# A change to a kernel

A Trainium2 kernel in raw Bass. Each change is traced through the code before it is run; then its result is given, and at the end why.

## The inputs

From the reference program:

~~~python
D_MODEL = 1024
BATCH = 1
SEQ = 2048
DEPTH = 1
PLE_DIM = 256
HEAD_DIM = 64
DIFF_HEADS = 4
DIFF_QK = 2 * HEAD_DIM
DIFF_V = 2 * HEAD_DIM
DIFF_WIDTH = DIFF_HEADS * DIFF_V
DIL_HEADS = 8
DIL_WIDTH = DIL_HEADS * HEAD_DIM
DIL_PATTERNS = ((128, 1), (512, 4), (2048, 16))
MIX_WIDTH = DIFF_WIDTH + DIL_WIDTH
Q_BLOCK = 128
NORM_EPS = 1e-6
MASK_VALUE = -1e30
IN_SPLIT_SIZES = (
    DIFF_HEADS * DIFF_QK,
    DIFF_HEADS * DIFF_QK,
    DIFF_WIDTH,
    DIL_WIDTH,
    DIL_WIDTH,
    DIL_WIDTH,
    MIX_WIDTH,
)
IN_WIDTH = sum(IN_SPLIT_SIZES)
IN_SPLIT_IDX = tuple(int(v) for v in np.cumsum(IN_SPLIT_SIZES)[:-1])
N_MIXERS = 4
EPS = 1e-6
NEG = -1e30
BIG = 1e30
T5_BUCKETS = 32
T5_MAX_DIST = 128
ATTN_HEADS = 16
HEAD_DIM_2 = D_MODEL // ATTN_HEADS
KV_HEADS = 4
GQA = ATTN_HEADS // KV_HEADS
SWA_WINDOW = 128
RWKV_HEAD = 64
RWKV_HEADS = D_MODEL // RWKV_HEAD
RWKV_LORA_W = 64
RWKV_LORA_A = 64
RWKV_GN_EPS = 64e-5
NSA_CMP_LEN = 32
NSA_CMP_STRIDE = 16
LRU_C = 8.0
def setup_inputs(seed=0):
    out = dict(first_inputs(seed))
    for name, value in second_inputs(seed + 1).items():
        if name != "x":
            out[name + "_2"] = value
    return out
def setup_inputs(seed=0):
    import zlib
    import numpy as np
    out = dict(_drawn_inputs(seed))
    spreads = {}
    factors = {'mix_norm_g': 4.568,
     'diff_q_norm_g': 8.0,
     'diff_k_norm_g': 8.0,
     'lambda_q1': 7.343,
     'lambda_k2': 8.0,
     'diff_sub_norm_g': 8.0,
     'dil_q_norm_g': 8.0,
     'dil_k_norm_g': 8.0,
     'ple_norm_g': 200.0,
     'norm_g_2': 6.755,
     'a_sinks_2': 64.0}
    for name, (base, spread) in spreads.items():
        noise = np.random.default_rng([zlib.crc32(name.encode()), seed]).standard_normal(out[name].shape)
        drawn = base * np.exp(spread * noise) if base else spread * noise
        out[name] = __import__('jax').numpy.asarray(drawn.astype(out[name].dtype))
    for name, factor in factors.items():
        out[name] = (out[name] * factor).astype(out[name].dtype)
    return out
~~~

## The kernel

This version passes the check below. Parts that the changes do not touch are left out, as marked.

~~~python
import math
from contextlib import ExitStack
import numpy as np
import concourse.bass as bass
from concourse import mybir
ALU = mybir.AluOpType
ACT = mybir.ActivationFunctionType
F32 = mybir.dt.float32
F32R = mybir.dt.float32r
BF16 = mybir.dt.bfloat16
AX_X = mybir.AxisListType.X
P = 128
S = 2048
D = 1024
KT = D // P
NT = S // P
HD = 64
BANK = 512
# ... lines 19 to 22 left out
Q_HEADS = 16
KV_HEADS = 4
# ... lines 25 to 42 left out
    def sems(self, name, n):
        return [self.sem(f"{name}{i}") for i in range(n)]
# ... lines 45 to 122 left out
        for half in range(2):
# ... lines 124 to 129 left out
SWA_PAIRS = [((6, "silu_cols"), (7, "silu_cols")), ((4, "split"), (0, "split_scaled")),
# ... lines 131 to 133 left out
FORMS = 7
# ... lines 135 to 146 left out
        self.x_loaded = ph.sems("x_loaded", 8)
# ... lines 148 to 151 left out
    def slot(self, t):
        return self.x_first[:, t % 4] if t % 8 < 4 else self.x_second[:, t % 4]
    def place(self, n):
        return self.w_raw[:, :, 4 * (n % 2):4 * (n % 2) + 4, (n // 2) * P:(n // 2 + 1) * P]
    def raw(self, which, ts):
        slots = (self.x_first, self.x_second)[which // 2]
        return slots.rearrange("p t (k n) -> p k t n", n=P)[:, 4 * (which % 2):4 * (which % 2) + 4, ts]
# ... lines 159 to 176 left out
def first_projection(nc, c, x, gain, w, outputs, next_loads, lasting, qk):
    PAIRS_IN_ALL = 2 * len(IN_PAIRS)
    PLAIN = 8
    PRODUCTS = PLAIN + FORMS * (PAIRS_IN_ALL - 1)
    FINALS = 2 * QUAD_OUT * PAIRS_IN_ALL
    RING = 3
    ROOMS = 4
    FIRST_TILES = NT // 2
    PLACE_OF_FORM = (0, 1, 0, 2, 1, 0, 3)
# ... lines 186 to 217 left out
    def wait_all_stored(eng, upto=FINALS):
# ... lines 219 to 265 left out
        early = [m] if m < PRODUCTS and not (m >= PLAIN and form_of(m) == 2) else []
# ... lines 267 to 270 left out
        form = form_of(n)
        return 14 * (pair_of(n) - 1) + (0, 0, 2, 4, 6, 8, 12)[form] + (2 * j + 1 if form == 5 else j + 1)
    stored = lasting.sems("p_stored", ROOMS)
    with Phase(nc, "p") as ph:
        ident, heads2, eps = c["ident"], c["heads2"], c["eps"]
        inputs = StrassenInputs(ph, ph, x, w, IN_PAIRS, c["carry"])
# ... lines 277 to 283 left out
        u_b = ph.sb("u_b", [P, 2, BANK])
# ... lines 285 to 299 left out
        raw_by_dve = ph.sem("raw_by_dve")
        t1_made = ph.sem("t1_made")
        t3_made = ph.sem("t3_made")
        t4_made = ph.sem("t4_made")
# ... lines 304 to 465 left out
        def _(act):
            def make_x_hi(m):
                g, form, place = pair_of(m), form_of(m), x_place(m)
                if g >= 1 and form in SUM_OF_FORM:
                    wait_summed(act, g, SUM_OF_FORM[form])
                else:
                    inputs.wait_w(act, g, place)
                if m >= RING:
                    act.wait_ge(acc_full, 2 * (m - RING) + 2)
                act.activation(x_hi[:, m % RING], inputs.place(place), ACT.Copy).then_inc(x_hi_made, 1)
# ... lines 476 to 492 left out
            def scale_rows(t):
                act.wait_ge(inverted, t + 1)
                act.activation(inputs.slot(t), inputs.slot(t), ACT.Copy, scale=inv[:, t:t + 1]).then_inc(normed, 1)
            def make_t2_hi(half, n):
                act.wait_ge(t4_made if half else t2_made, 4 * half + n + 1)
                if half == 1:
                    act.wait_ge(acc_full, 2 * (first_of(len(IN_PAIRS) - 1) + 2) + 2)
                act.activation(y_at(y_hi, 2, n), t2_of(half, n), ACT.Copy).then_inc(y_hi_made, 1)
# ... lines 501 to 503 left out
            def make_y_hi(half, form):
# ... lines 505 to 657 left out
        def _(dve):
# ... lines 659 to 672 left out
            def keep_raw(t):
                dve.wait_ge(turned, t + 1)
                dve.wait_ge(inputs.gain_t_loaded, 16)
                dve.tensor_tensor(inputs.slot(t).rearrange("p (k n) -> p k n", n=P),
                                  turn_bank(t).rearrange("p a (b n) -> p (a b) n", n=P),
                                  gain_t[:, :].unsqueeze(2).to_broadcast([P, KT, P]), ALU.mult).then_inc(raw_by_dve, 1)
# ... lines 679 to 684 left out
            def sum_t1(ts):
                dve.tensor_tensor(y_raw(2, ts), y_raw(2, ts), y_raw(0, ts), ALU.subtract).then_inc(t1_made, 1)
            def sum_t2(half, n):
                dve.wait_ge(t1_made, 1 + half)
                dve.wait_ge(y_lo_made, (5, 14)[half] + n * half)
                dve.tensor_tensor(t2_of(half, n), y_raw(3, n), y_raw(2, n), ALU.subtract).then_inc(t2_made, 1)
            def sum_t3_t4(half, n):
                dve.wait_ge(t2_made, 4 * half + n + 1)
                dve.tensor_tensor(y_raw(0, n), t2_of(half, n), y_raw(0, n), ALU.subtract).then_inc(t3_made, 1)
                dve.tensor_tensor(y_raw(1, n), y_raw(1, n), t2_of(half, n), ALU.subtract).then_inc(t4_made, 1)
            def make_t2_lo(half, n):
                dve.wait_ge(y_hi_made, (5, 14)[half] + n + 1)
                dve.tensor_tensor(y_at(y_lo, 2, n), t2_of(half, n), y_at(y_hi, 2, n).bitcast(F32), ALU.subtract)\
                   .then_inc(y_lo_made, 1)
            def make_y_lo(half, form):
                dve.wait_ge(y_hi_made, y_need[half][form])
                dve.tensor_tensor(y_at(y_lo, form, ALL), y_raw(RAW_OF_FORM[form], ALL),
                                  y_at(y_hi, form, ALL).bitcast(F32), ALU.subtract).then_inc(y_lo_made, 1)
# ... lines 703 to 706 left out
            def add_parts(n, j):
# ... lines 708 to 804 left out
        def _(pe):
            def transposes(t):
                pe.wait_ge(normed, t + 1)
                if t >= 4:
                    pe.wait_ge(raw_by_dve, (1, 5, 6, 7)[t - 4])
                out = turn_bank(t)
                for kt in range(KT):
                    mm = pe.transpose(out[:, kt // 4, (kt % 4) * P:(kt % 4 + 1) * P],
                                      inputs.slot(t)[:, kt * P:(kt + 1) * P], ident[:, :])
                mm.then_inc(turned, 1)
# ... lines 815 to 841 left out
            for n in range(PRODUCTS):
                g, form = pair_of(n), form_of(n)
                for j in range(2):
# ... lines 845 to 871 left out
                    if j == 1 and row_at(n - 1) is not None:
                        turn_rows(n - 1, 1)
            if norm_at(PRODUCTS - 1) is not None:
                sum_squares(PRODUCTS - 1)
            if row_at(PRODUCTS - 1) is not None:
# ... lines 877 to 890 stand in the diff
    RING = 3
    READY = inputs.READY
    PLACE_OF_FORM = (0, 1, 0, 2, 1, 0, 3)
# ... lines 894 to 916 left out
    def x_ops_at(n):
        late = [n + RING - 1] if n >= FORMS and n % FORMS == 0 else []
        early = [n + RING] if n + RING < PRODUCTS and n % FORMS != FORMS - 1 else []
# ... lines 920 to 926 left out
        before = QUAD_OUT * g + i
# ... lines 928 to 938 left out
    stored = lasting.sems("s_stored", 2)
# ... lines 940 to 942 left out
    with Phase(nc, "s") as ph:
# ... lines 944 to 950 left out
        u_b = ph.sb("u_b", [P, 2, BANK])
        out_lo = ph.sb("out_lo", [P, 2, BANK])
        t2 = ph.sb("t2", [P, 2, 4, P])
# ... lines 954 to 959 left out
        raw_by_dve = ph.sem("raw_by_dve")
        t1_made = ph.sem("t1_made")
        t3_made = ph.sem("t3_made")
        t4_made = ph.sem("t4_made")
# ... lines 964 to 975 left out
        staged = ph.sems("staged", 2)
        block = ph.block()
        y_raw = inputs.raw
        def y_at(part, form, ts):
            return part[:, form].rearrange("p k (t n) -> p k t n", n=P)[:, :, ts]
        def turn_bank(t):
            first = 2 * ((t - READY) % 2)
# ... lines 983 to 985 left out
        RAW_OF_FORM = {0: 0, 1: 1, 3: 2, 4: 3, 5: 0, 6: 1}
        ALL = slice(0, 4)
# ... lines 988 to 994 stand in the diff
                c_half, t_half = SIDE_OF_FINAL[i]
                for j in range(2):
# ... lines 997 to 1001 left out
                    if kind in SPLITS:
                        outputs.store_part(sp, kind, col, k, 1, out_lo[:, j], stored[j])
                    else:
                        outputs.store(sp, kind, col, k, out_hi[:, j], stored[j])
            for n in range(PRODUCTS):
# ... lines 1007 to 1018 left out
                if n == LAST_GROUP + handed.KEYS + 1:
                    sp.wait_ge(acc_full, 2 * n)
                    handed.load_keys(sp, 0)
                if n == PRODUCTS - 1:
                    sp.wait_ge(x_lo_made, PRODUCTS)
                    handed.load_w(sp, handed.READY, next_inputs.w_t)
        @block.gpsimd
        def _(pool):
            rest = inv[:, READY:NT]
# ... lines 1028 to 1033 stand in the diff
                    pool.wait_ge(x_lo_made, FORMS * g + form + 4)
                    inputs.load_w(pool, g + 1, (2, 1, 0, 3)[form])
                if n in x_loads_at:
# ... lines 1037 to 1040 left out
            for n in range(handed.READY):
                handed.make_w_lo(pool, n)
        @block.scalar
        def _(act):
            def make_x_hi(m):
                g, form = m // FORMS, m % FORMS
                place = PLACE_OF_FORM[form]
                if form in SUM_OF_FORM:
                    wait_summed(act, g, SUM_OF_FORM[form])
                else:
                    inputs.wait_w(act, g, place)
                if m >= RING:
                    act.wait_ge(acc_full, 2 * (m - RING) + 2)
                act.activation(x_hi[:, m % RING], inputs.place(place), ACT.Copy).then_inc(x_hi_made, 1)
            def make_first_hi(half):
                act.wait_ge(inputs.first_kept, 2 * READY)
                kts = slice(2 * half, 2 * half + 2)
                act.activation(y_at(y_hi, 0, ALL)[:, kts], y_raw(0, ALL)[:, kts], ACT.Copy).then_inc(y_hi_made, 1)
            def scale_rows(t):
                act.wait_ge(inverted, 1)
                inputs.wait_x(act, t)
                act.activation(inputs.slot(t), inputs.slot(t), ACT.Copy, scale=inv[:, t:t + 1]).then_inc(normed, 1)
            def make_t2_hi(half, n):
                act.wait_ge(t2_made, 2 * half + n + 1)
                if half == 1:
                    act.wait_ge(acc_full, 2 * (SECOND - FORMS + 2) + 2)
                act.activation(y_at(y_hi, 2, part_of(half, n)), t2_at(half, n), ACT.Copy).then_inc(y_hi_made, 1)
            def make_y_hi(half, form):
                if half == 1:
                    act.wait_ge(acc_full, 2 * (SECOND - FORMS + form) + 2)
                if form in (0, 1) and half == 1:
                    act.wait_ge(raw_by_dve, NT - READY)
# ... lines 1073 to 1082 stand in the diff
            def keep_p1(g, j):
                act.wait_ge(acc_full, 2 * FORMS * g + j + 1)
                if g >= 1:
                    act.wait_ge(summed, sums(g - 1, 6, j))
                act.activation(u_a[:, j], bank_of(FORMS * g, j), ACT.Copy, scale=scale_of(g, j)).then_inc(p1_kept, 1)
            def finish(g, i, j):
# ... lines 1089 to 1092 left out
                act.wait_ge(stored[j], emptied(g, i, j))
                if kind == "silu_cols":
                    act.activation(out_hi[:, j], out_lo[:, j], ACT.Silu).then_inc(staged[j], 1)
                    if (g, i, j) == (*LAST, 1):
                        c_half, t_half = SIDE_OF_FINAL[i]
                        act.wait_ge(staged[j], QUAD_OUT * g + i + 1)
                        outputs.store(act, kind, SWA_PAIRS[g % len(SWA_PAIRS)][j][0],
                                      4 * c_half + 2 * (g // len(SWA_PAIRS)) + t_half, out_hi[:, j], stored[j])
                else:
# ... lines 1102 to 1104 left out
                    outputs.store_part(act, kind, SWA_PAIRS[g % len(SWA_PAIRS)][j][0],
                                       4 * c_half + 2 * (g // len(SWA_PAIRS)) + t_half, 0, out_hi[:, j], stored[j])
            make_first_hi(0)
            make_x_hi(0)
# ... lines 1109 to 1124 stand in the diff
                if n in weights_at:
                    used_up = weights_at[n]
                    act.wait_ge(acc_full, 2 * (LAST_GROUP + used_up) + 2)
                    for block in range(2 * used_up, 2 * used_up + 2):
                        handed.make_w_hi(act, block)
                for j in range(2):
                    if form == 0:
# ... lines 1132 to 1138 stand in the diff
                if n in scales_at:
                    scale_rows(scales_at[n])
                if n in t2_steps:
                    make_t2_hi(1, t2_steps[n])
                elif n in split_at:
                    make_y_hi(1, split_at[n])
        @block.vector
        def _(dve):
# ... lines 1147 to 1150 left out
            def sum_s1(g):
                for n in (2, 3):
                    inputs.wait_w(dve, g, n)
                dve.tensor_tensor(inputs.place(2), inputs.place(2), inputs.place(3), ALU.add).then_inc(x_summed, 1)
            def sum_s2(g):
                wait_summed(dve, g, 1)
                dve.wait_ge(x_lo_made, FORMS * g + 1)
                dve.tensor_tensor(inputs.place(0), inputs.place(2), inputs.place(0), ALU.subtract).then_inc(x_summed, 1)
            def sum_s4(g):
                wait_summed(dve, g, 2)
                dve.wait_ge(x_lo_made, FORMS * g + 2)
                dve.tensor_tensor(inputs.place(1), inputs.place(1), inputs.place(0), ALU.subtract).then_inc(x_summed, 1)
            def sum_s3(g):
                wait_summed(dve, g, 3)
                dve.wait_ge(x_lo_made, FORMS * g + 3)
                dve.tensor_tensor(inputs.place(0), inputs.place(3), inputs.place(0), ALU.subtract).then_inc(x_summed, 1)
# ... lines 1167 to 1171 left out
            def keep_raw(t):
                dve.wait_ge(turned, t - READY + 1)
                dve.wait_ge(inputs.gain_t_loaded, 16)
                dve.tensor_tensor(inputs.slot(t).rearrange("p (k n) -> p k n", n=P),
                                  turn_bank(t).rearrange("p a (b n) -> p (a b) n", n=P),
                                  gain_t[:, :].unsqueeze(2).to_broadcast([P, KT, P]), ALU.mult).then_inc(raw_by_dve, 1)
            def sum_t1(ts):
                dve.tensor_tensor(y_raw(2, ts), y_raw(2, ts), y_raw(0, ts), ALU.subtract).then_inc(t1_made, 1)
# ... lines 1180 to 1190 stand in the diff
                   .then_inc(t2_made, 1)
            def sum_t3_t4(half, n):
                part = part_of(half, n)
                dve.wait_ge(t2_made, 2 * half + n + 1)
                dve.wait_ge(y_lo_made, y_need[half][1])
                dve.tensor_tensor(y_raw(0, part), t2_at(half, n), y_raw(0, part), ALU.subtract).then_inc(t3_made, 1)
                dve.tensor_tensor(y_raw(1, part), y_raw(1, part), t2_at(half, n), ALU.subtract).then_inc(t4_made, 1)
            def make_t2_lo(half, n):
                dve.wait_ge(y_hi_made, y_need[half][1] + n + 1)
                part = part_of(half, n)
                dve.tensor_tensor(y_at(y_lo, 2, part), t2_at(half, n), y_at(y_hi, 2, part).bitcast(F32), ALU.subtract)\
                   .then_inc(y_lo_made, 1)
            def make_y_lo(half, form):
                dve.wait_ge(y_hi_made, y_need[half][form])
                dve.tensor_tensor(y_at(y_lo, form, ALL), y_raw(RAW_OF_FORM[form], ALL),
                                  y_at(y_hi, form, ALL).bitcast(F32), ALU.subtract).then_inc(y_lo_made, 1)
            def add_parts(n, j):
# ... lines 1208 to 1212 left out
                    dve.wait_ge(summed, sums(g, form - 1, j))
                else:
# ... lines 1215 to 1220 stand in the diff
                if form == 5:
                    dve.scalar_tensor_tensor(out=u_a[:, j], in0=bank_of(n, j), scalar=scale_of(g, j), in1=u_a[:, j],
                                             op0=ALU.mult, op1=ALU.add).then_inc(summed, 1)
# ... lines 1224 to 1228 left out
            def keep_rows(g, i, j):
                r = row_no[g, i, j]
                dve.wait_ge(row_turned, r + 1)
                dve.wait_ge(stored[j], emptied(g, i, j))
# ... lines 1233 to 1235 left out
            make_first_lo(1)
            make_y_lo(0, 1)
# ... lines 1238 to 1257 stand in the diff
                g, form = n // FORMS, n % FORMS
                for j in range(2):
# ... lines 1260 to 1270 stand in the diff
                for m in x_ops_at(n):
                    make_x_lo(m)
# ... lines 1273 to 1280 left out
                if n == 21:
                    dve.wait_ge(raw_by_dve, NT - READY)
# ... lines 1283 to 1290 left out
        def _(pe):
            def transposes(t):
                pe.wait_ge(normed, t - READY + 1)
                if t >= READY + 2:
                    pe.wait_ge(raw_by_dve, t - READY - 1)
                out = turn_bank(t)
                for kt in range(KT):
                    mm = pe.transpose(out[:, kt // 4, (kt % 4) * P:(kt % 4 + 1) * P],
                                      inputs.slot(t)[:, kt * P:(kt + 1) * P], ident[:, :])
                mm.then_inc(turned, 1)
# ... lines 1301 to 1310 left out
            for n in range(PRODUCTS):
                g, form = n // FORMS, n % FORMS
                half = g // len(SWA_PAIRS)
                for j in range(2):
# ... lines 1315 to 1322 left out
                    for kt in range(4):
                        if n == 0 and j == 0 and kt % 2 == 0:
                            pe.wait_ge(y_lo_made, kt // 2 + 1)
                        for m, (x_part, y_part) in enumerate(((x_hi, y_hi), (x_hi, y_lo), (x_lo, y_hi))):
# ... lines 1327 to 1334 stand in the diff
                        for side in range(2):
                            if kind_of((n - 1) // FORMS, side) == "rows":
# ... lines 1337 to 1342 left out
class DiffInputs:
    QUAD = 4 * P
    QUADS = S // QUAD
    def __init__(self, ph, cols, carry):
# ... lines 1347 to 1350 left out
        self.q_loaded = ph.sems("diff_q_loaded", 2)
# ... lines 1352 to 1361 left out
        for half in range(2):
# ... lines 1363 to 1376 left out
        self.raw = carry[:, 0:4].rearrange("p (a b) n -> p a (b n)", a=2)
# ... lines 1378 to 1415 left out
def diff_attention(nc, c, inputs, wait_z_stored, lambdas, cols, rows, a_rows, a_sums, a_squares, bias, lasting):
# ... lines 1417 to 1427 left out
    with Phase(nc, "d") as ph:
# ... lines 1429 to 1448 left out
        turn = ph.banks("turn", 2)
# ... lines 1450 to 1737 left out
            def transposes(m, group):
                wait_mixed(pe, m, group)
                wait_turn_free(pe, m, group)
                for b in range(8):
                    kt = 8 * group + b
                    for side in range(2):
                        at = slice(side * HD, (side + 1) * HD)
                        mm = pe.transpose(turn[:, side, b * HD:(b + 1) * HD], e[at, m % 3, 0, kt * P:(kt + 1) * P],
                                          ident[at, at])
                mm.then_inc(turned, 1)
# ... lines 1748 to 1795 left out
def dilated_attention(nc, c, wait_a_stored, cols, rows, o_parts, bias, w_next, a_sums, a_squares, root, lasting,
# ... lines 1797 to 1807 left out
    SLOTS = 16
# ... lines 1809 to 1829 left out
    stored = lasting.sems("o_stored", SLOTS)
# ... lines 1831 to 1833 left out
    with Phase(nc, "l") as ph:
        ident = c["ident"]
        raw, raw_loaded = bias.raw, bias.raw_loaded
# ... lines 1837 to 1847 left out
        turn = ph.banks("turn", 2)
# ... lines 1849 to 2177 left out
def over_tiles(eng, body, head=0, between=None):
# ... lines 2179 to 2187 left out
def over_quads(eng, body, head=0):
# ... lines 2189 to 2191 left out
        for slot in range(4):
            body(4 * turn + slot, 2 * turn + slot // 2, slot % 2, True, turn, slot)
    for slot in range(4):
        t = NT - 4 + slot
        body(t, t // 2, t % 2, t + 1 < NT, NT // 4 - 1, slot)
class CarriedWeights:
    def __init__(self, ph, name, matrix, carry):
        self.src = matrix.rearrange("(kt p) n -> kt p n", p=P)
        self.raw = carry
        self.loaded = ph.sem(f"{name}_loaded")
    def load(self, sp, kt):
        sp.dma_start(self.raw[:, kt], self.src[kt]).then_inc(self.loaded, 16)
class MergeInputs:
# ... lines 2205 to 2212 left out
    def load(self, sp):
        sp.dma_start(self.a[:, :], self.a_src).then_inc(self.a_loaded, 16)
        sp.dma_start(self.z[:, :], self.z_src).then_inc(self.z_loaded, 16)
        sp.dma_start(self.gain[:, 0:1], column(self.gain_src), allow_slow_non_contiguous=True).then_inc(self.gain_loaded, 16)
class SplitWeights:
    def __init__(self, ph, carried, extra=None):
# ... lines 2219 to 2227 left out
    def make_lo(self, eng, kts):
        for kt in kts:
            which = kt % 2
            eng.wait_ge(self.hi_made, kt + 1)
            eng.tensor_tensor(self.lo[:, kt], self.carried.raw[:, kt], self.hi[:, kt].bitcast(F32), ALU.subtract)\
               .then_inc(self.lo_made[which], 1)
# ... lines 2234 to 2240 left out
def merge_and_project(nc, c, wait_o_stored, first_in, x, w_mine, w_next, a_rows, root, o_parts, z1, x2, sq_sums, t5_table,
# ... lines 2242 to 2245 left out
    x2_t = x2.rearrange("(t p) d -> t p d", p=P)
    a_t = a_rows.rearrange("(t p) n -> t p n", p=P)
    o_t = [o.rearrange("(t p) a b -> t p (a b)", p=P) for o in o_parts]
    AHEAD = 3
    FIRST = 3
    stored = lasting.sems("x2_stored", AHEAD)
# ... lines 2252 to 2254 left out
    with Phase(nc, "m") as ph:
# ... lines 2256 to 2259 left out
        xt = ph.sb("xt", [P, AHEAD, D])
# ... lines 2261 to 2275 left out
        turn = ph.banks("turn", 2)
# ... lines 2277 to 2281 left out
        x_loaded = ph.sems("x_loaded", AHEAD)
# ... lines 2283 to 2296 left out
        added = ph.sem("added")
# ... lines 2298 to 2386 left out
        def make_y_lo(eng, t, half):
            at = slice(4 * half, 4 * half + 4)
            eng.wait_ge(y_hi_made, y_part(t, half))
            eng.tensor_tensor(y_lo[:, t % 2, at], y[:, at], y_hi[:, t % 2, at].bitcast(F32), ALU.subtract)\
                .then_inc(y_lo_made, 1)
# ... lines 2392 to 2408 left out
        def _(act):
# ... lines 2410 to 2412 left out
            def make_y_hi(t, half):
                at = slice(4 * half, 4 * half + 4)
                if t >= 2:
                    act.wait_ge(projected, t - 1)
                act.wait_ge((a_gated, b_gated)[half], t + 1)
                act.activation(y_hi[:, t % 2, at], y[:, at], ACT.Copy).then_inc(y_hi_made, 1)
# ... lines 2419 to 2445 left out
        def _(dve):
            def weigh_top(t):
                par = t % AHEAD
# ... lines 2449 to 2457 left out
            def weigh_rest(t):
                par = t % AHEAD
# ... lines 2460 to 2618 left out
class GateInputs:
    AHEAD = 4
    ROOTED_FIRST = 12
    def __init__(self, ph, x2, emb, norm_gain, xt):
        self.x2_t = x2.rearrange("(t p) d -> t p d", p=P)
        self.emb_t = emb.rearrange("(t p) d -> t p d", p=P)
        self.norm_gain = norm_gain
        self.xt = xt
        self.et = ph.sb("et", [P, self.AHEAD, emb.shape[1]])
        self.gain_all = ph.sb("gain_all", [P, D])
        self.inv = ph.sb("inv", [P, NT])
        self.half_down = ph.sb("half_down", [P, 1])
        self.root_step = ph.sem("root_step")
# ... lines 2632 to 2640 stand in the diff
        own = self.inv[:, at]
        if part == 0:
            pool.memset(self.half_down[:, :], -0.5).then_inc(self.root_step, 1)
        pool.tensor_scalar(own, sq_sums[:, at], 1.0 / D, EPS, ALU.mult, ALU.add).then_inc(self.root_step, 1)
        pool.wait_ge(self.root_step, 2 + part)
        pool.tensor_tensor(own, own, self.half_down[:, 0:1].to_broadcast([P, at.stop - at.start]), ALU.pow)\
# ... lines 2647 to 2657 stand in the diff
        p_raw = ph.sb("p_raw", [P, ET, D])
        p_hi = ph.sb("p_hi", [P, ET, D], F32R)
        p_lo = ph.sb("p_lo", [P, ET, D], F32R)
        xt, et, gain_all, inv = early.xt, early.et, early.gain_all, early.inv
        x_loaded, gain_loaded = early.x_loaded, early.gain_loaded
        new = ph.sb("new", [P, 2, D])
# ... lines 2664 to 2668 left out
        turn = ph.banks("turn", 3)
# ... lines 2670 to 2683 left out
        multiplied = ph.sem("multiplied")
        added = ph.sem("added")
# ... lines 2686 to 2699 stand in the diff
                sp.dma_start(p_raw[:, kt], p_t[kt]).then_inc(p_loaded, 16)
            wait_x2_stored(sp)
            for t in range(NT):
# ... lines 2703 to 2709 stand in the diff
                    for n in (0, 1, 2, 3):
                        swa_inputs.load_w(sp, 0, n)
                    sp.dma_start(next_gain[:, :], row_on_all(swa_gain, P)).then_inc(next_gain_loaded, 16)
                    swa_inputs.load_gain_t(sp, swa_gain)
# ... lines 2714 to 2725 stand in the diff
            first = swa_inputs.inv[:, 0:swa_inputs.READY]
            pool.memset(swa_inputs.half_down[:, :], -0.5).then_inc(next_set, 1)
            pool.wait_ge(squared, swa_inputs.READY)
            pool.tensor_scalar(first, sq_sums3[:, 0:swa_inputs.READY], 1.0 / D, EPS, ALU.mult, ALU.add).then_inc(next_set, 1)
            pool.wait_ge(next_set, 2)
            pool.tensor_tensor(first, first, swa_inputs.half_down[:, 0:1].to_broadcast([P, swa_inputs.READY]), ALU.pow)\
                .then_inc(next_rooted, 1)
        @block.scalar
        def _(act):
# ... lines 2735 to 2742 left out
            act.activation(p_hi[:, :], p_raw[:, :], ACT.Copy).then_inc(p_hi_made, 1)
# ... lines 2744 to 2748 left out
            def body(t, i, par, more):
# ... lines 2750 to 2759 left out
                act.wait_ge(added, t + 1)
                own = sq_sums3[:, t:t + 1] if isinstance(t, int) else sq_sums3[:, bass.ds(t, 1)]
                act.activation(sig[:, :], new[:, par], ACT.Square, accum_out=own).then_inc(squared, 1)
            def body_of_quad(t, i, par, more, turn, slot):
                body(t, i, par, more)
            over_quads(act, body_of_quad, head=1)
        @block.vector
        def _(dve):
            dve.wait_ge(gain_loaded, 16)
            dve.wait_ge(early.rooted, 1)
            def norm(t, turn, slot):
# ... lines 2771 to 2777 stand in the diff
                dve.tensor_tensor(h_lo[:, par], turn[:, :].rearrange("p a (b n) -> p (a b) n", n=P)[:, 0:KT + ET],
                                  h_hi[:, par].bitcast(F32), ALU.subtract).then_inc(lo_made, 1)
            norm(0, 0, 0)
            w.make_lo(dve, range(0, 2))
            make_lo(0, 0, 0)
            w.make_lo(dve, range(2, KT))
            dve.wait_ge(early.rooted, 2)
            wait_x2_stored(dve)
# ... lines 2786 to 2820 stand in the diff
                        dve.wait_ge(swa_inputs.w_loaded[n], 32)
                    dve.tensor_tensor(swa_inputs.place(2), swa_inputs.place(2), swa_inputs.place(3), ALU.add)\
                       .then_inc(swa_inputs.first_summed, 1)
            over_quads(dve, body, head=1)
        @block.tensor
        def _(pe):
            g_hi, g_lo = w.hi, w.lo
            def transposes(t, slot):
                pe.wait_ge(normed, t + 1)
                pe.wait_ge(lo_made, t)
                for k in range(KT + ET):
                    src = h[:, k * P:(k + 1) * P] if k < KT else et[:, slot, (k - KT) * P:(k - KT + 1) * P]
                    mm = pe.transpose(turn[:, k // 4, (k % 4) * P:(k % 4 + 1) * P], src, ident[:, :])
                mm.then_inc(turned, 1)
# ... lines 2835 to 2846 left out
            def turn_next(t, point):
                n = next_half(t, point)
                if n is not None:
                    pe.wait_ge(swa_inputs.first_normed, n // 2 + 1)
                    if n >= 1:
                        pe.wait_ge(swa_inputs.first_kept, n)
# ... lines 2853 to 2856 left out
            def body(t, i, par, more, turn, slot):
# ... lines 2858 to 2861 left out
                project(t, gate, par, 0, (g_hi, g_lo), range(3, 5), KT)
                if more:
                    transposes(t + 1, (slot + 1) % 4)
                turn_next(t, 1)
                project(t, gate, par, 0, (g_hi, g_lo), range(5, KT), KT).then_inc(gated, 1)
                turn_next(t, 2)
                pe.wait_ge(multiplied, t)
# ... lines 2869 to 2874 stand in the diff
    log = np.log(np.maximum(dist, 1).astype(np.float32) / np.float32(exact)) / np.float32(math.log(P / exact))
    large = np.minimum(exact + (log * np.float32(BUCKETS - exact)).astype(np.int32), BUCKETS - 1)
# ... lines 2877 to 2936 left out
class HandedOver:
    READY = 4
# ... lines 2939 to 2953 left out
        form = (0, 1, 5, 6)[n // 2]
# ... lines 2955 to 2958 left out
        for half in range(2):
# ... lines 2960 to 2967 left out
        for half in range(2):
# ... lines 2969 to 2972 left out
def window_and_project(nc, c, inputs, handed, wait_gates_stored, v2, z2, x3, final_gain, result):
# ... lines 2974 to 2979 left out
    with Phase(nc, "w") as ph:
# ... lines 2981 to 3003 left out
        unused, gain_all, xt = inputs.tokens[:, 0], inputs.tokens[:, 1], inputs.tokens[:, 2:4]
# ... lines 3005 to 3007 left out
        turn = ph.banks("turn", 2)
# ... lines 3009 to 3012 left out
        x_loaded = ph.sems("x_loaded", 2)
# ... lines 3014 to 3032 left out
        added = ph.sem("added")
# ... lines 3034 to 3038 left out
        stored = ph.sems("stored", 2)
# ... lines 3040 to 3093 left out
        def _(pool):
            def make_y_lo(hh):
                t, at = hh // 2, slice(4 * (hh % 2), 4 * (hh % 2) + 4)
                pool.wait_ge(y_hi_made, hh + 1)
                pool.tensor_tensor(y_lo[:, t % 2, at], y[:, at], y_hi[:, t % 2, at].bitcast(F32), ALU.subtract)\
                    .then_inc(y_lo_made, 1)
# ... lines 3100 to 3143 left out
        def _(act):
# ... lines 3145 to 3163 left out
            def make_y_hi(hh):
                t, at = hh // 2, slice(4 * (hh % 2), 4 * (hh % 2) + 4)
                act.wait_ge(gated, hh + 1)
                if t >= 2:
                    act.wait_ge(projected, 2 * (t - 1))
                act.activation(y_hi[:, t % 2, at], y[:, at], ACT.Copy).then_inc(y_hi_made, 1)
# ... lines 3170 to 3190 left out
        def _(dve):
# ... lines 3192 to 3231 left out
            def norm(m):
# ... lines 3233 to 3244 left out
            def add(t, n):
# ... lines 3246 to 3250 left out
            def scale(t):
# ... lines 3252 to 3359 left out
def build(nc, a, choice, result):
# ... lines 3361 to 3366 left out
    x2, x3 = scratch("x2", S, D), scratch("x3", S, D)
    q2, k2 = scratch("q2", NT, P, Q_HEADS, P), scratch("k2", NT, HD, 2, KV_HEADS, P)
    v2, z2 = scratch("v2", S, KV_HEADS * HD), scratch("z2", NT, P, KT, P)
    by_distance = scratch("by_distance", Q_HEADS, SPREAD)
    tables = scratch("tables", P, Q_HEADS, WIN)
    with Phase(nc, "k") as ph:
        c = constants(nc, ph)
        w_merge = CarriedWeights(ph, "w_merge", a["w_out"], c["carry"])
        w_gate = CarriedWeights(ph, "w_gate", a["w_ple_gate"], c["carry"])
# ... lines 3376 to 3381 left out
        sq_sums = ph.sb("sq_sums", [P, NT])
# ... lines 3383 to 3385 left out
        sq_sums3 = ph.sb("sq_sums3", [P, NT])
        with Phase(nc, "b") as held:
            bias = DilatedBias(held, c["carry"])
            wait_a_stored = diff_attention(nc, c, diff_inputs, wait_z_stored, [a[f"lambda_{n}"] for n in ("q1", "k1", "q2", "k2")], cols, rows, a_rows, a_sums,
# ... lines 3390 to 3395 left out
        with Phase(nc, "j") as swa_held:
            swa_inputs = SwaInputs(swa_held, ph, x3, a["a_w_in_2"], SWA_PAIRS, c["carry"])
            with Phase(nc, "e") as held:
                early = GateInputs(held, x2, a["p"], a["ple_norm_g"], swa_inputs.x_second)
# ... lines 3400 to 3411 stand in the diff
            swa_held.clear()
        ph.clear()
# ... lines 3414 to 3431 left out
~~~

## The check

Each version is built for the chip and then run in the instruction-level simulator with its race detector on. The run must end, and the outputs must be finite and agree with the reference within bounds. A version can fail by a data race, a semaphore race, a deadlock, NaN or inf, wrong values, a read of memory that it has not written, or a refusal by the build. The simulator fills memory that was never written with NaN and refuses most reads of bytes that still belong to an earlier tile.

## Change 1, to the kernel above

~~~diff
--- before.py
+++ after.py
@@ -877,14 +877,15 @@
                 turn_rows(PRODUCTS - 1, 1)
     return wait_all_stored
 class SwaInputs(StrassenInputs):
-    READY = 7
+    READY = 8
+    TURN_ORDER = (0, 1, 2, 3, 7, 4, 5, 6)
     def __init__(self, ph, lasting, x, w, pairs, carry):
         super().__init__(ph, lasting, x, w, pairs, carry)
         self.first_normed = ph.sem("first_normed")
         self.first_summed = ph.sem("first_summed")
         self.first_kept = ph.sem("first_kept")
         self.first_t1_made = ph.sem("first_t1_made")
-def second_projection(nc, c, inputs, outputs, next_inputs, handed, lasting, sq_sums):
+def second_projection(nc, c, wait_x3_stored, inputs, outputs, next_inputs, handed, lasting, sq_sums):
     PAIRS_IN_ALL = 2 * len(SWA_PAIRS)
     PRODUCTS = FORMS * PAIRS_IN_ALL
     SECOND = FORMS * len(SWA_PAIRS)
@@ -988,7 +989,9 @@
         def part_of(half, n):
             return n if half == 1 else slice(2 * n, 2 * n + 2)
         def t2_at(half, n):
-            return t2[:, n % 2] if half == 1 else t2[:, :].rearrange("p t k n -> p k t n")
+            if half == 1:
+                return t2[:, n % 2]
+            return t2[:, :].rearrange("p t k n -> p k t n") if n == 0 else u_b[:, :].rearrange("p t (k n) -> p k t n", n=P)
         @block.sync
         def _(sp):
             def store(g, i):
@@ -1028,6 +1031,7 @@
             pool.tensor_scalar(rest, sq_sums[:, READY:NT], 1.0 / D, EPS, ALU.mult, ALU.add).then_inc(rooted, 1)
             pool.wait_ge(rooted, 1)
             pool.tensor_tensor(rest, rest, half_down[:, 0:1].to_broadcast([P, NT - READY]), ALU.pow).then_inc(inverted, 1)
+            wait_x3_stored(pool)
             for n in range(PRODUCTS):
                 g, form = n // FORMS, n % FORMS
                 if form < 4 and g + 1 < PAIRS_IN_ALL:
@@ -1073,10 +1077,9 @@
                 elif form in (0, 1):
                     act.wait_ge(inputs.first_kept, 2 * READY)
                 elif form == 3:
-                    act.wait_ge(inputs.first_t1_made, 1)
-                    act.wait_ge(t1_made, 1 + half)
+                    act.wait_ge(t1_made if half else inputs.first_t1_made, 2 - half)
                 elif form == 4:
-                    act.wait_ge(raw_by_dve, (NT - READY) * half + 1 - half)
+                    act.wait_ge(raw_by_dve if half else inputs.first_kept, NT - READY if half else 2 * READY)
                 else:
                     act.wait_ge((t3_made, t4_made)[form - 5], 4 * half + 2)
                 act.activation(y_at(y_hi, form, ALL), y_raw(RAW_OF_FORM[form], ALL), ACT.Copy).then_inc(y_hi_made, 1)
@@ -1109,16 +1112,16 @@
             make_first_hi(1)
             make_y_hi(0, 1)
             make_x_hi(1)
-            scale_rows(READY)
             keep_p1(0, 0)
             make_t2_hi(0, 0)
+            make_t2_hi(0, 1)
             make_x_hi(2)
             keep_p1(0, 1)
-            make_t2_hi(0, 1)
             make_y_hi(0, 3)
+            make_x_hi(3)
+            make_y_hi(0, 4)
             finish(0, 0, 0)
             finish(0, 0, 1)
-            make_x_hi(3)
             make_x_hi(4)
             for n in range(2, PRODUCTS):
                 g, form = n // FORMS, n % FORMS
@@ -1132,7 +1135,7 @@
                         keep_p1(g, j)
                     elif form in FINAL_OF_FORM:
                         finish(g, FINAL_OF_FORM[form], j)
-                if 2 <= n <= 4:
+                if 3 <= n <= 4:
                     make_y_hi(0, n + 2)
                 for m in x_ops_at(n):
                     make_x_hi(m)
@@ -1180,11 +1183,9 @@
             def sum_t2(half, n):
                 if half == 0:
                     dve.wait_ge(inputs.first_kept, 2 * READY)
-                    dve.wait_ge((inputs.first_t1_made, t1_made)[n], 1)
-                    if n == 1:
-                        dve.wait_ge(raw_by_dve, 1)
+                    dve.wait_ge(inputs.first_t1_made, n + 1)
                 else:
-                    dve.wait_ge(t1_made, 2)
+                    dve.wait_ge(t1_made, 1)
                     if n >= 2:
                         dve.wait_ge(y_lo_made, y_need[1][1] + n - 1)
                 dve.tensor_tensor(t2_at(half, n), y_raw(3, part_of(half, n)), y_raw(2, part_of(half, n)), ALU.subtract)\
@@ -1215,6 +1216,8 @@
                     dve.wait_ge(summed, sums(g, 5, j) + 1)
                 if form in FINAL_OF_FORM:
                     wait_low_room(dve, g, FINAL_OF_FORM[form], j)
+                if n == 3:
+                    dve.wait_ge(t4_made, 2)
                 out, other = (None, (out_lo, u_a), (u_a, u_a), (u_b, u_a), (out_lo, u_b), (out_lo, u_b), (out_lo, u_a))[form]
                 dve.scalar_tensor_tensor(out=out[:, j], in0=bank_of(n, j), scalar=scale_of(g, j), in1=other[:, j],
                                          op0=ALU.mult, op1=ALU.add).then_inc(summed, 1)
@@ -1238,20 +1241,21 @@
             make_x_lo(1)
             sum_s2(0)
             sum_t2(0, 0)
-            sum_t3_t4(0, 0)
+            sum_t2(0, 1)
             make_t2_lo(0, 0)
+            make_t2_lo(0, 1)
             make_x_lo(2)
-            keep_raw(READY)
-            dve.wait_ge(raw_by_dve, 1)
-            sum_t1(slice(2, 4))
-            sum_t2(0, 1)
-            make_t2_lo(0, 1)
             add_parts(1, 0)
             add_parts(1, 1)
+            wait_x3_stored(dve)
             make_y_lo(0, 3)
             make_x_lo(3)
             sum_s4(0)
+            make_y_lo(0, 4)
             make_x_lo(4)
+            add_parts(2, 0)
+            add_parts(2, 1)
+            sum_t3_t4(0, 0)
             sum_t3_t4(0, 1)
             sum_s3(0)
             for n in range(2, PRODUCTS):
@@ -1260,11 +1264,11 @@
                     if n >= 4 and (n - 2) % FORMS in FINAL_OF_FORM and kind_of((n - 2) // FORMS, j) == "rows":
                         keep_rows((n - 2) // FORMS, FINAL_OF_FORM[(n - 2) % FORMS], j)
                 for j in range(2):
-                    if form >= 1:
+                    if form >= 1 and n > 2:
                         add_parts(n, j)
                     if form in FINAL_OF_FORM:
                         finish(g, FINAL_OF_FORM[form], j)
-                if 2 <= n <= 4:
+                if 3 <= n <= 4:
                     make_y_lo(0, n + 2)
                 if n >= FORMS and form == 0:
                     sum_s2(g)
@@ -1327,8 +1331,6 @@
                             mm = pe.matmul(bank_of(n, j), x_part[:, n % RING, j, kt], y_part[:, form, kt],
                                            start=(kt == 0 and m == 0), stop=(kt == 3 and m == 2))
                     mm.then_inc(acc_full, 1)
-                    if n == 0 and j == 1:
-                        transposes(READY)
                     if j == 0 and n in turns_at:
                         transposes(turns_at[n])
                     if j == 1 and n >= 2 and (n - 1) % FORMS in FINAL_OF_FORM:
@@ -2632,9 +2634,9 @@
         self.rooted = ph.sem("rooted")
         self.x_loaded = ph.sems("x_loaded", self.AHEAD)
         self.gain_loaded = ph.sem("gain_loaded")
-    def load(self, sp, t):
+    def load(self, sp, t, place=None):
         slot = t % self.AHEAD
-        sp.dma_start(self.xt[:, slot], self.x2_t[t]).then_inc(self.x_loaded[slot], 16)
+        sp.dma_start(self.xt[:, slot] if place is None else place, self.x2_t[t]).then_inc(self.x_loaded[slot], 16)
         sp.dma_start(self.et[:, slot], self.emb_t[t]).then_inc(self.x_loaded[slot], 16)
     def make_roots(self, pool, sq_sums, part):
         at = (slice(0, self.ROOTED_FIRST), slice(self.ROOTED_FIRST, NT))[part]
@@ -2647,11 +2649,16 @@
             .then_inc(self.rooted, 1)
     def load_gain(self, sp):
         sp.dma_start(self.gain_all[:, :], row_on_all(self.norm_gain, P)).then_inc(self.gain_loaded, 16)
-def gate_and_embed(nc, c, wait_x2_stored, sq_sums, w_mine, emb, w_proj, early, x3, sq_sums3, swa_inputs, swa_gain):
+def gate_and_embed(nc, c, wait_x2_stored, sq_sums, w_mine, emb, w_proj, early, x3, sq_sums3, swa_inputs, swa_gain,
+                   lasting):
     E = emb.shape[1]
     ET = E // P
     x3_t = x3.rearrange("(t p) d -> t p d", p=P)
     p_t = w_proj.rearrange("(kt p) n -> kt p n", p=P)
+    stored = lasting.sems("x3_stored", 2)
+    def wait_x3_stored(eng):
+        for s in range(2):
+            eng.wait_ge(stored[s], 16 * NT // 2)
     with Phase(nc, "g") as ph:
         ident = c["ident"]
         w = SplitWeights(ph, w_mine)
@@ -2686,14 +2693,15 @@
         next_set = ph.sem("next_set")
         next_rooted = ph.sem("next_rooted")
         next_gain_loaded = ph.sem("next_gain_loaded")
-        stored = ph.sems("stored", 2)
         next_turned = ph.sem("next_turned")
         block = ph.block()
         def next_half(t, point):
-            n = 4 * t + point - (4 * (NT - 4) + 2) if isinstance(t, int) else -1
+            n = 4 * t + point - 4 * (NT - 4) if isinstance(t, int) else -1
             return n if n >= 0 else None
         def next_half_at(n):
-            return swa_inputs.slot(n // 2)[:, (n % 2) * BANK:(n % 2 + 1) * BANK]
+            return swa_inputs.slot(swa_inputs.TURN_ORDER[n // 2])[:, (n % 2) * BANK:(n % 2 + 1) * BANK]
+        def x_of(t, slot):
+            return p_raw[:, 0] if isinstance(t, int) and t == NT - 1 else xt[:, slot]
         @block.sync
         def _(sp):
             for kt in range(ET):
@@ -2703,7 +2711,7 @@
                 sp.wait_ge(added, t + 1)
                 if t + 4 < NT:
                     sp.wait_ge(turned, t + 1)
-                    early.load(sp, t + 4)
+                    early.load(sp, t + 4, x_of(t + 4, (t + 4) % 4))
                 sp.dma_start(x3_t[t], new[:, t % 2]).then_inc(stored[t % 2], 16)
                 if t == 4:
                     w.wait_made(sp, KT)
@@ -2714,12 +2722,10 @@
                     for n in range(4):
                         sp.wait_ge(stored[n % 2], 16 * (n // 2 + 1))
                         swa_inputs.load_x(sp, n)
-                if t >= NT - 4:
-                    n = t - (NT - 8)
+                if NT - 5 <= t < NT - 1:
+                    n = (7, 4, 5, 6)[t - (NT - 5)]
                     sp.wait_ge(stored[n % 2], 16 * (n // 2 + 1))
                     swa_inputs.load_x(sp, n)
-            for s in range(2):
-                sp.wait_ge(stored[s], 16 * NT // 2)
         @block.gpsimd
         def _(pool):
             early.make_roots(pool, sq_sums, 1)
@@ -2771,7 +2777,7 @@
                 dve.wait_ge(x_loaded[slot], 32 * (turn + 1))
                 dve.wait_ge(turned, t)
                 scale = inv[:, t:t + 1] if isinstance(t, int) else inv[:, bass.ds(t, 1)]
-                dve.scalar_tensor_tensor(out=h[:, :], in0=xt[:, slot], scalar=scale, in1=gain_all[:, :],
+                dve.scalar_tensor_tensor(out=h[:, :], in0=x_of(t, slot), scalar=scale, in1=gain_all[:, :],
                                          op0=ALU.mult, op1=ALU.mult).then_inc(normed, 1)
             def make_lo(t, i, par):
                 dve.wait_ge(hi_made, t + 1)
@@ -2786,35 +2792,39 @@
             def make_p_lo():
                 dve.wait_ge(p_hi_made, 1)
                 dve.tensor_tensor(p_lo[:, :], p_raw[:, :], p_hi[:, :].bitcast(F32), ALU.subtract).then_inc(p_lo_made, 1)
-            def norm_next(n):
+            def norm_next(k):
+                n = swa_inputs.TURN_ORDER[k]
                 dve.wait_ge(swa_inputs.x_loaded[n], 16)
                 dve.scalar_tensor_tensor(out=swa_inputs.slot(n), in0=swa_inputs.slot(n), scalar=swa_inputs.inv[:, n:n + 1],
                                          in1=next_gain[:, :], op0=ALU.mult, op1=ALU.mult)\
                    .then_inc(swa_inputs.first_normed, 1)
+            def sum_first_t1(part, kept):
+                dve.wait_ge(swa_inputs.first_kept, kept)
+                dve.tensor_tensor(swa_inputs.raw(2, part), swa_inputs.raw(2, part), swa_inputs.raw(0, part), ALU.subtract)\
+                   .then_inc(swa_inputs.first_t1_made, 1)
             def body(t, i, par, more, turn, slot):
-                if more:
-                    norm(t + 1, turn + (slot + 1) // 4, (slot + 1) % 4)
-                    if isinstance(t, int) and t == 0:
-                        make_p_lo()
-                    make_lo(t + 1, i + par, 1 - par)
                 if isinstance(t, int) and t == NT - 4:
                     dve.wait_ge(next_rooted, 1)
                     dve.wait_ge(next_gain_loaded, 16)
                     norm_next(0)
+                if more:
+                    norm(t + 1, turn + (slot + 1) // 4, (slot + 1) % 4)
+                    make_lo(t + 1, i + par, 1 - par)
+                if isinstance(t, int) and t == NT - 4:
+                    norm_next(1)
                 if isinstance(t, int) and t == NT - 1:
-                    norm_next(6)
-                    dve.wait_ge(swa_inputs.first_kept, 11)
-                    dve.tensor_tensor(swa_inputs.raw(2, slice(0, 2)), swa_inputs.raw(2, slice(0, 2)),
-                                      swa_inputs.raw(0, slice(0, 2)), ALU.subtract).then_inc(swa_inputs.first_t1_made, 1)
+                    norm_next(7)
+                    sum_first_t1(slice(0, 2), 13)
+                    sum_first_t1(slice(2, 4), 15)
                 dve.wait_ge(embedded, t + 1)
                 dve.wait_ge(sig_made, t + 1)
                 dve.wait_ge(stored[par], 16 * i)
                 dve.tensor_tensor(new[:, par], proj[:, :].rearrange("p a b -> p (a b)"), sig[:, :], ALU.mult)\
                    .then_inc(multiplied, 1)
                 dve.wait_ge(multiplied, t + 1)
-                dve.tensor_tensor(new[:, par], new[:, par], xt[:, slot], ALU.add).then_inc(added, 1)
+                dve.tensor_tensor(new[:, par], new[:, par], x_of(t, slot), ALU.add).then_inc(added, 1)
                 if isinstance(t, int) and NT - 4 <= t < NT - 1:
-                    for n in ((1, 2), (3, 4), (5,))[t - (NT - 4)]:
+                    for n in ((2, 3), (4, 5), (6,))[t - (NT - 4)]:
                         norm_next(n)
                 if isinstance(t, int) and t == NT - 3:
                     for n in (2, 3):
@@ -2869,6 +2879,7 @@
                 project(t, proj, par, KT, (p_hi, p_lo), range(ET), ET).then_inc(embedded, 1)
                 turn_next(t, 3)
             over_quads(pe, body, head=1)
+    return wait_x3_stored
 def bucket_choice():
     exact = BUCKETS // 2
     dist = np.maximum(2 * P - 1 - np.arange(SPREAD), 0)
@@ -3400,12 +3411,12 @@
                 wait_x2_stored = merge_and_project(nc, c, wait_o_stored, merge_inputs, a["x"], w_merge, w_gate, a_rows,
                                                    root, o_parts, z1, x2, sq_sums, a["t5_table_2"], choice, by_distance,
                                                    tables, early, ph)
-                gate_and_embed(nc, c, wait_x2_stored, sq_sums, w_gate, a["p"], a["w_ple_proj"], early, x3, sq_sums3, swa_inputs,
-                               a["norm_g_2"])
+                wait_x3_stored = gate_and_embed(nc, c, wait_x2_stored, sq_sums, w_gate, a["p"], a["w_ple_proj"], early, x3, sq_sums3, swa_inputs,
+                               a["norm_g_2"], ph)
                 held.clear()
             with Phase(nc, "h") as held:
                 handed = HandedOver(held, swa_inputs.x_second, c["carry"], q2, k2)
-                wait_gates_stored = second_projection(nc, c, swa_inputs, SwaOutputs(q2, k2, v2, z2),
+                wait_gates_stored = second_projection(nc, c, wait_x3_stored, swa_inputs, SwaOutputs(q2, k2, v2, z2),
                                                       window_inputs, handed, ph, sq_sums3)
                 window_and_project(nc, c, window_inputs, handed, wait_gates_stored, v2, z2, x3, a["final_g_2"], result)
                 held.clear()
~~~

### Trace

1. Hunks in order.
   - `SwaInputs`: `READY` 7 to 8, with `TURN_ORDER` added.
   - `second_projection`: takes `wait_x3_stored`; `t2_at(0, 1)` now lives in `u_b`; Pool and DVE call the new wait.
   - ACT and DVE of that phase: waits move to `first_t1_made` and `first_kept`; `scale_rows(READY)`, `keep_raw(READY)`, one `sum_t1` and PE `transposes(READY)` go; forms 3 and 4 and product 2 are reordered; product 3 waits on `t4_made`.
   - `GateInputs.load`: optional `place`.
   - `gate_and_embed`: `stored` becomes the lasting `x3_stored`; `next_half` starts at 0; `x_of` puts tile 15 in `p_raw[:, 0]`; SP loads tiles 7, 4, 5, 6 at t = 11..14; the DVE body is reordered.
   - `build`: passes the returned wait.

2. `TURN_ORDER` against halves. `next_half` gives n = 4t + point - 48, so t = 12 gives 0..3 and t = 15 gives 12..15: 16 halves, 8 tiles. `turn_next` needs `first_normed` at n//2 + 1. The DVE norms k = 0 and 1 during t = 12, then 2, 3 at its end, 4, 5 at the end of 13, 6 at the end of 14, 7 at the start of 15. PE at t = 12 needs 2, at t = 13 needs 4, at t = 14 needs 6, at t = 15 needs 7 and then 8. Each is issued earlier on the DVE than the PE turn that needs it, so these counts agree.

3. Are the `first_kept` counts 13 and 15 right for `sum_first_t1`? `raw(2, ts)` is the first four k of `x_second` tiles 4..7. Part 0 reads tiles 4 and 5; tile 5 is entry 6 of the order, its first half is n = 12, hence 13 kept. Part 1 reads tiles 6 and 7; tile 6 is entry 7, first half n = 14, hence 15. The counts match. The PE reaches n = 14 at `turn_next(t, 2)`, before the last `proj` multiply, while the DVE waits before `embedded`; the printed PE order allows it.

4. Slots loaded by SP. At t = 11, `sp.wait_ge(added, t + 1)` gives 12, so tile 11's use of x_second slot 3 is over. Then `load(15, p_raw[:, 0])` runs and `load_x(7)` takes slot 3, after `stored[1]` reaches 64, which is x3 tile 7. At t = 12, 13, 14 tiles 4, 5, 6 take slots 0, 1, 2 after `added` 13, 14, 15. The x3 sources need 48, 48 and 64, each naming the right store. Tile 15's embedding stays in `et` slot 3.

5. `p_raw[:, 0]` as tile 15's home: who else reads `p_raw`? ACT makes `p_hi` from it, and `make_p_lo` on the DVE is
   `dve.tensor_tensor(p_lo[:, :], p_raw[:, :], p_hi[:, :].bitcast(F32), ALU.subtract).then_inc(p_lo_made, 1)`.
   Where is that called? The old body had, inside `if more:`,
   `if isinstance(t, int) and t == 0:` / `make_p_lo()`.
   Both lines are removed, and no added line calls it. The rewritten body now runs `norm(t + 1, ...)`, then `make_lo(t + 1, ...)`, with only the t = 12 and t = 15 cases around them.

6. Could a call stand elsewhere in the DVE block? The printed start is `norm(0, 0, 0)`, `w.make_lo(dve, range(0, 2))`, `make_lo(0, 0, 0)`, `w.make_lo(dve, range(2, KT))`, two waits, then the definition of `make_p_lo`, which is directly followed by `norm_next`, `sum_first_t1` and `body`. After the body comes `over_quads(dve, body, head=1)`. The function is local to the DVE block. The hunk offsets (+6 before, +10 after, consistent with the lines shown) leave no hidden insertion. So `make_p_lo` is defined and never executed: `p_lo` is never written and `p_lo_made` stays 0.

7. Consequence. PE reads it in every tile: `project(t, proj, par, KT, (p_hi, p_lo), range(ET), ET).then_inc(embedded, 1)`. The PE's wait on `p_lo_made` is among left-out lines; the semaphore's only printed purpose is to tell that reader, since `p_lo` is written by the DVE and read by the PE. With such a wait at 1, the PE stops at tile 0 before `embedded` reaches 1. The DVE then stops at `dve.wait_ge(embedded, t + 1)` with t = 0, `added` never reaches 1, and SP stops at `sp.wait_ge(added, t + 1)`. Nothing else can raise `p_lo_made`. Were there no such wait, the matmul would read unwritten `p_lo`.

8. Remaining places, second phase. `u_b` as `t2_at(0, 1)`: [P, 2, 512] viewed as p k t n with k = 4, n = 128 has the shape of `t2`'s view. Product 3 is the first to write `u_b`; `dve.wait_ge(t4_made, 2)` follows the last reader on the DVE, `sum_t3_t4(0, 1)`. ACT's reader `make_t2_hi(0, 1)` is covered because `make_t2_lo(0, 1)` waits on its `y_hi_made` earlier on the DVE. Form 4's high part in half 0 now waits for `first_kept` 16, which covers all raw 3 tiles. `sum_t1` once in this phase agrees with `t1_made` 1 for half 1.

9. `x3_stored`: 16 stores over two semaphores give 128 each, equal to `16 * NT // 2`. The DVE's wait precedes the later reuse of gate-phase buffers, and Pool's precedes its loads; these are not reached if step 7 holds.

10. Ranking. The dropped `make_p_lo()` call is certain on every schedule and is met at the first tile of the gate phase, before any of the reorganised code matters. The expected form is a stall on `p_lo_made`; the weaker alternative, should the left-out PE lines not wait, is a read of unwritten `p_lo`. The forecast is a deadlock.

Verdict before the run: it deadlocks (chance of passing: 4 in 100).

### Result

The version deadlocked.

~~~text
DeadlockException: Deadlock detected!
simulate(): machine quiescent with 34 timeline(s) still parked — deadlock:
  core 0 I-26364: parked on SemWait { wait: SyncWait { sync_type: semaphore, id: 246, ant_name: Some("g_added"), wait_mode: sem_ge_imm, wait_value: Some(1), wait_reg: None }, receive_overhead_ns: 0 }
  core 0 I-26466: parked on SemWait { wait: SyncWait { sync_type: semaphore, id: 248, ant_name: Some("g_squared"), wait_mode: sem_ge_imm, wait_value: Some(8), wait_reg: None }, receive_overhead_ns: 35 }
  core 0 I-26492: parked on SemWait { wait: SyncWait { sync_type: semaphore, id: 246, ant_name: Some("g_added"), wait_mode: sem_ge_imm, wait_value: Some(1), wait_reg: None }, receive_overhead_ns: 8 }
  core 0 I-26682: parked on SemWait { wait: SyncWait { sync_type: semaphore, id: 180, ant_name: Some("g_embedded"), wait_mode: sem_ge_imm, wait_value: Some(1), wait_reg: None }, receive_overhead_ns: 11 }
  core 0 I-26972: parked on SemWait { wait: SyncWait { sync_type: semaphore, id: 186, ant_name: Some("g_p_lo_made"), wait_mode: sem_ge_imm, wait_value: Some(1), wait_reg: None }, receive_overhead_ns: 29 }
[cut]
~~~

## Trying a fix

Steps 5 to 7 found it: `g_p_lo_made` parked at 1 is the PE's wait on the dropped `make_p_lo()`; `g_embedded` at 1 and both `g_added` waits at 1 follow. The message is cut there. The repair restores the call at t = 0, between `norm` and `make_lo`.

~~~diff
--- before.py
+++ after.py
@@ -2810,4 +2810,6 @@
                 if more:
                     norm(t + 1, turn + (slot + 1) // 4, (slot + 1) % 4)
+                    if isinstance(t, int) and t == 0:
+                        make_p_lo()
                     make_lo(t + 1, i + par, 1 - par)
                 if isinstance(t, int) and t == NT - 4:
~~~

The call runs once, before the DVE's first wait on `embedded`, and raises `p_lo_made` to 1. Its read of `p_raw` precedes `added` 12, after which SP loads tile 15 there. The stall hid the later code: the wait for `first_kept` 15 rests on unprinted ACT lines, and the early write of `u_b` on the memory layout. The counts recounted from printed lines agree, so a pass is likely. Chance of passing: 88 in 100.

The patched version passed the check.

The run confirms the cause: with `make_p_lo()` back at `t == 0` the version ends and agrees with the reference; on a chip it was not run. The patch cures the fault and gives up no part of the change. That the parked `g_p_lo_made` wait is the PE's remains a reading of left-out lines, and the pass also answers the forecast's doubt about `first_kept` 15 in the simulator.

## Why change 1 failed

The deciding rule, from the code and the first run, is that a wait whose only increment is never issued cannot be met. Before the change the one call under `if more:` at `t == 0` both wrote `p_lo` and raised its semaphore. A chip would hang too: the Trainium skill's page on debugging hangs lists an unsatisfiable set of semaphore waits as a usual cause.

The trace in hindsight. Steps 5 and 6 decided it: the removed call, then the check that no other call stands in the vector block. Step 7 rested on a left-out wait and said so; the message shows that such a wait exists, which rules out its alternative, a read of unwritten `p_lo`.

Step 9's remark that the vector engine's `wait_x3_stored(dve)` precedes reuse of gate-phase buffers rests on unprinted addresses, since `sum_t2(0, 1)`, `add_parts(1, 0)` and `add_parts(1, 1)` write before it. The patched version keeps that order and passes in the simulator, with the counts of steps 2 to 4 and 8 unchanged.

To carry over. When a loop body is rewritten or reordered, list each call removed from it and find where each is made again or why it is no longer needed, especially a one-time call that is the only writer of a buffer and the only increment of a semaphore another engine waits on.
